# A change to a kernel

A Trainium2 kernel in Tile. Each change is traced through the code before it is run; then its result is given, and at the end why.

## The inputs

From the reference program:

~~~python
D_MODEL = 1024
BATCH = 1
SEQ = 512
DEPTH = 1
A_HEADS = 8
A_KV_HEADS = 2
A_HEAD_DIM = 64
WINDOW = 128
BLOCK = 128
B_HEADS = 8
B_NOPE_DIM = 64
B_ROPE_DIM = 32
B_V_DIM = 64
B_Q_RANK = 768
B_KV_RANK = 256
ROPE_THETA = 10000.0
N_GROUPS = 4
EXPERTS_PER_GROUP = 8
N_EXPERTS = N_GROUPS * EXPERTS_PER_GROUP
EXPERT_FF = 256
TOP_K_IN_GROUP = 2
LN_EPS = 1e-5
RMS_EPS = 1e-6
DEEPNORM_ALPHA = (2 * DEPTH) ** 0.25
DEEPNORM_BETA = (8 * DEPTH) ** -0.25
A_Q_COLS = A_HEADS * A_HEAD_DIM
A_KV_COLS = A_KV_HEADS * A_HEAD_DIM
A_WIDTH = A_HEADS * A_HEAD_DIM
B_WIDTH = B_HEADS * B_V_DIM
MIX_WIDTH = A_WIDTH + B_WIDTH
IN_SPLITS = (A_Q_COLS,
             A_Q_COLS + A_KV_COLS,
             A_Q_COLS + 2 * A_KV_COLS,
             A_Q_COLS + 2 * A_KV_COLS + B_Q_RANK,
             A_Q_COLS + 2 * A_KV_COLS + B_Q_RANK + B_KV_RANK)
IN_COLS = A_Q_COLS + 2 * A_KV_COLS + B_Q_RANK + B_KV_RANK + B_ROPE_DIM
NEG_BIG = -1e30
_drawn_inputs = setup_inputs
def setup_inputs(seed: int = 0) -> dict:
    key = jax.random.key(seed)
    ks = jax.random.split(key, 26)
    L, D = DEPTH, D_MODEL
    f32 = jnp.float32
    def nrm(k, shape, scale):
        return jax.random.normal(k, shape, f32) * scale
    offs = jax.random.randint(ks[1], (BATCH, 1), 0, 4096, dtype=jnp.int32)
    positions = jnp.arange(SEQ, dtype=jnp.int32)[None, :] + offs
    return {
        "x": nrm(ks[0], (BATCH, SEQ, D), 1.0),
        "positions": positions,
        "ln_emb_g": 1.0 + nrm(ks[2], (D,), 0.02),
        "ln_emb_b": nrm(ks[3], (D,), 0.02),
        "w_in": nrm(ks[4], (L, D, IN_COLS), D ** -0.5),
        "a_sink": nrm(ks[5], (L, A_HEADS), 1.0),
        "q_a_norm_g": 1.0 + nrm(ks[6], (L, B_Q_RANK), 0.02),
        "w_q_b": nrm(ks[7], (L, B_Q_RANK, B_HEADS * (B_NOPE_DIM + B_ROPE_DIM)), B_Q_RANK ** -0.5),
        "kv_a_norm_g": 1.0 + nrm(ks[8], (L, B_KV_RANK), 0.02),
        "w_kv_b": nrm(ks[9], (L, B_KV_RANK, B_HEADS * (B_NOPE_DIM + B_V_DIM)), B_KV_RANK ** -0.5),
        "out_norm_a_g": 1.0 + nrm(ks[10], (L, A_WIDTH), 0.02),
        "out_norm_b_g": 1.0 + nrm(ks[11], (L, B_WIDTH), 0.02),
        "w_out": nrm(ks[12], (L, MIX_WIDTH, D), MIX_WIDTH ** -0.5 * DEEPNORM_BETA),
        "ln_attn_g": 1.0 + nrm(ks[13], (L, D), 0.02),
        "ln_attn_b": nrm(ks[14], (L, D), 0.02),
        "w_group": nrm(ks[15], (L, D, N_GROUPS), D ** -0.5),
        "b_group": nrm(ks[16], (L, N_GROUPS), 0.01),
        "w_expert": nrm(ks[17], (L, D, N_EXPERTS), D ** -0.5),
        "b_expert": nrm(ks[18], (L, N_EXPERTS), 0.01),
        "w_gate": nrm(ks[19], (L, N_EXPERTS, D, EXPERT_FF), D ** -0.5),
        "w_up": nrm(ks[20], (L, N_EXPERTS, D, EXPERT_FF), D ** -0.5),
        "w_down": nrm(ks[21], (L, N_EXPERTS, EXPERT_FF, D), EXPERT_FF ** -0.5 * DEEPNORM_BETA),
        "ln_ffn_g": 1.0 + nrm(ks[22], (L, D), 0.02),
        "ln_ffn_b": nrm(ks[23], (L, D), 0.02),
    }
def setup_inputs(seed=0):
    import zlib
    import numpy as np
    out = dict(_drawn_inputs(seed))
    spreads = {}
    factors = {'a_sink': 8.0,
     'q_a_norm_g': 5.322,
     'kv_a_norm_g': 4.053,
     'out_norm_a_g': 42.89,
     'out_norm_b_g': 45.474,
     'b_group': 27.894,
     'b_expert': 8.0,
     'ln_ffn_g': 22.529,
     'ln_ffn_b': 23.212}
    for name, (base, spread) in spreads.items():
        noise = np.random.default_rng([zlib.crc32(name.encode()), seed]).standard_normal(out[name].shape)
        drawn = base * np.exp(spread * noise) if base else spread * noise
        out[name] = __import__('jax').numpy.asarray(drawn.astype(out[name].dtype))
    for name, factor in factors.items():
        out[name] = (out[name] * factor).astype(out[name].dtype)
    return out
~~~

## The kernel

This version passes the check below. Parts that the changes do not touch are left out, as marked.

~~~python
from collections import deque
from contextlib import ExitStack
import numpy as np
import concourse.bass as bass
import concourse.bacc as bacc
import concourse.tile as tile
from concourse.bass import ds
from concourse import mybir
from concourse.bass_utils import run_bass_kernel_spmd
F32 = mybir.dt.float32
F32R = mybir.dt.float32r
BF16 = mybir.dt.bfloat16
I32 = mybir.dt.int32
U32 = mybir.dt.uint32
AF = mybir.ActivationFunctionType
ALU = mybir.AluOpType
AX = mybir.AxisListType
P = 128
S = 512
D = 1024
NT = S // P
NK = D // P
H = 8
NE = 32
FF = 256
CAP = 64
NCOMB = 2
LN_EPS = 1e-5
RMS_EPS = 1e-6
ALPHA = 2.0 ** 0.25
BIG = 1e30
C_ID = 0
C_IOTA = C_ID + 128
C_TOK = C_IOTA + CAP
C_DESC = C_TOK + NT
C_CAPS = C_DESC + NE
C_KEEP = C_CAPS + 7
C_MASK = C_KEEP
C_TRI = C_MASK + 384
C_INVA = C_TRI + 128
C_INVB = C_INVA + 32
C_N = C_INVB + 16
# ... lines 43 to 58 left out
def f32v(ap):
    return ap.bitcast(F32)
def build(tc, A, out, dbg=None):
    nc = tc.nc
    V, SC, PO, PE, SY = nc.vector, nc.scalar, nc.gpsimd, nc.tensor, nc.sync
    top = ExitStack()
    def pool(stack, name, bufs=1, side="left", space=None):
        if space is None:
            return stack.enter_context(tc.tile_pool(name=name, bufs=bufs, side=side, reuse_waits="tile"))
        return stack.enter_context(tc.tile_pool(name=name, bufs=bufs, space=space, reuse_waits="tile"))
    def dump(name, ap):
        if dbg is not None and name in dbg:
            SY.dma_start(out=dbg[name], in_=ap)
    yd = nc.dram_tensor("moe_rows", (2 * S, D), F32, kind="Internal").ap()
    side = deque()
    def tick(width=1):
        for g in list(side)[:width]:
            try:
                next(g)
            except StopIteration:
                side.remove(g)
    with top:
# ... lines 81 to 83 left out
        z = [hp.tile([P, D], F32, name=f"z{t}") for t in range(NT)]
        Mb = [hp.tile([P, NE], BF16, name=f"Mb{t}") for t in range(NT)]
        cnti = hp.tile([P, NE // 2 + 1], I32, name="cnti")
        cmb = [hp.tile([P, NE, 3], F32R, name=f"cmb{t}") for t in range(NT)]
        posm = [hp.tile([P, NE], F32, name=f"posm{t}") for t in range(NT)]
        m1 = pool(top, "m1")
        qall = m1.tile([P, NT, H, P], F32R, name="qall", tag="gu2")
        kall = m1.tile([P, 2, 2, S], F32R, name="kall", tag="dn2")
        vas = ExitStack()
        vap = pool(vas, "va")
        va0 = vap.tile([P, NT, P], F32, name="va0")
# ... lines 95 to 101 left out
        cst = cp.tile([P, C_KEEP], F32, name="cst")
        xs = []
        def load_x(t):
            x_ = lp.tile([P, D], F32, name="xt", bufs=3)
            for i in range(2):
                SY.dma_start(out=x_[:, 512 * i:512 * i + 512], in_=A["x"][0, t * P:(t + 1) * P, 512 * i:512 * i + 512])
            xs.append(x_)
        def bvec(pl, src, n, name):
            t = pl.tile([P, n], F32, name=name)
            SY.dma_start(out=t, in_=src.partition_broadcast(P))
            return t
# ... lines 113 to 116 left out
        def chunk_load(pieces):
            n = sum(w for _, w in pieces)
            hs = []
            for kk in range(2):
                wf = wp.tile([P, 4, 512], F32, name="wf", bufs=2)
# ... lines 122 to 127 left out
                wh = wp.tile([P, 4, 512], F32R, name="wh", bufs=2)
                wl = wp.tile([P, 4, 512], F32R, name="wl", bufs=2)
# ... lines 130 to 132 left out
        ident = cst[:, C_ID:C_ID + P]
# ... lines 134 to 137 left out
        mhalf = cp.tile([P, 4], F32, name="mhalf")
        V.memset(mhalf, -0.5)
        def rsqrt(dst, src, mul, eps, post=None):
            n = dst.shape[-1]
            t = small.tile([P, n], F32, name="rsq_t")
            V.tensor_scalar(t, src, mul, eps, ALU.mult, ALU.add)
            if post is None:
                PO.tensor_tensor(dst, t, mhalf[:, :n], ALU.pow)
            else:
                t2 = small.tile([P, n], F32, name="rsq_t2")
                PO.tensor_tensor(t2, t, mhalf[:, :n], ALU.pow)
                V.tensor_scalar(dst, t2, post, None, ALU.mult)
        def ln_stats(src):
            st = small.tile([P, 2, 6], F32, name="ln_st")
            for i in range(2):
                V.bn_stats(st[:, i, :], src[:, 512 * i:512 * i + 512])
            mv = small.tile([P, 2], F32, name="ln_mv")
            V.bn_aggr(mv, st.rearrange("p a b -> p (a b)"))
            rs = small.tile([P, 1], F32, name="ln_rs")
            rsqrt(rs, mv[:, 1:2], 1.0, LN_EPS)
            return mv, rs
        def layer_norm(src, dst, g, b, tmp, parts=1):
            mv, rs = ln_stats(src)
            w = D // parts
            for i in range(parts):
                sl = slice(w * i, w * i + w)
                V.scalar_tensor_tensor(tmp[:, sl], src[:, sl], mv[:, 0:1], g[:, sl], ALU.subtract, ALU.mult)
                V.scalar_tensor_tensor(dst[:, sl], tmp[:, sl], rs, b[:, sl], ALU.mult, ALU.add)
        def split(src, hi, lo, ev=None):
            SC.copy(hi, src)
            (ev or V).tensor_tensor(lo, src, f32v(hi), ALU.subtract)
        def mm3(ps, ah, al, bh, bl, first, last):
            PE.matmul(ps, ah, bh, start=first, stop=False)
            PE.matmul(ps, ah, bl, start=False, stop=False)
            PE.matmul(ps, al, bh, start=False, stop=last)
        ps = pool(top, "ps", bufs=1, space=bass.MemoryType.PSUM)
        def pmm():
            return ps.tile([P, 512], F32, name="pmm", bufs=2)
        def pwo():
            return ps.tile([P, 512], F32, name="pwo", bufs=2)
        def ptr(dt=F32):
            return ps.tile([P, 512], dt, name="ptr", bufs=2)
        def pac():
            return ps.tile([P, 512], F32, name="pac", bufs=1)
        over = []
        def psd(kind):
            tag = {"sum": "pwo", "turn": "ptr" if over else "psd", "logit": "pac" if over else "psd"}.get(kind, "psd")
            return ps.tile([P, 512], F32, name="psd", tag=tag, bufs=2 if tag in ("ptr", "pwo") else 1)
        flip = [0]
        def pproj():
            flip[0] += 1
            return pwo() if flip[0] % 2 else pmm()
        hth = hpl.tile([P, NK, S], F32R, name="hth")
        htl = hpl.tile([P, NK, S], F32R, name="htl")
        chunks = []
        for t in range(NT):
# ... lines 194 to 197 left out
            tmp = lp.tile([P, D], F32, name="lnt")
# ... lines 199 to 212 left out
        cst2 = tp.tile([P, C_N - C_INVA], F32, name="cst2")
        SY.dma_start(out=cst2, in_=A["cst"][:, C_INVA:])
        posi = tp.tile([P, NT], I32, name="posi")
        SY.dma_start(out=posi, in_=A["positions"][0].rearrange("(t p) -> p t", p=P))
        posf = tp.tile([P, NT], F32, name="posf")
        V.tensor_copy(posf, posi)
        NF = 48
        ang = tp.tile([P, NT, NF], F32, name="ang")
# ... lines 221 to 223 left out
        kf = tp.tile([P, NT, NF], F32, name="kf")
        MAGIC = 12582912.0
# ... lines 226 to 234 left out
        hpi = tp.tile([P, 1], F32, name="hpi")
        V.memset(hpi, float(np.pi / 2))
        sn = tp.tile([P, NT, NF], F32, name="sn")
        cs = tp.tile([P, NT, NF], F32, name="cs")
        SC.activation(sn, ang, AF.Sin)
        V.scalar_tensor_tensor(ang, ang, -1.0, ang, ALU.mult, ALU.max)
        SC.activation(cs, ang, AF.Sin, bias=hpi, scale=-1.0)
        def rope_tab(o, n, mul, nm):
            ct = cqp.tile([P, NT, 2, n], F32, name=f"ct{nm}")
            st = cqp.tile([P, NT, 2, n], F32, name=f"st{nm}")
            for j in range(2):
                V.tensor_scalar(ct[:, :, j, :], cs[:, :, o:o + n], mul, None, ALU.mult)
                V.tensor_scalar(st[:, :, j, :], sn[:, :, o:o + n], mul if j else -mul, None, ALU.mult)
            return ct, st
# ... lines 249 to 251 left out
        def rope(dst, src, tab, t, nh, n, scr, scale=None):
            ct, st = tab
            w = 2 * n
            t1 = scr.tile([P, nh, w], F32, name="rp1")
            t2 = scr.tile([P, nh, w], F32, name="rp2")
# ... lines 257 to 272 left out
        rbias = cp.tile([P, 36], F32, name="rbias")
        SY.dma_start(out=rbias[:, 0:4], in_=A["b_group"][0].partition_broadcast(P))
        SY.dma_start(out=rbias[:, 4:36], in_=A["b_expert"][0].partition_broadcast(P))
        gq = cp.tile([P, 6], F32, name="gq")
        gkv = cp.tile([P, 2], F32, name="gkv")
        goa = cp.tile([P, 4], F32, name="goa")
        gob = cp.tile([P, 4], F32, name="gob")
# ... lines 280 to 283 left out
        identr = cqp.tile([P, P], F32R, name="identr")
        V.tensor_copy(identr, ident)
        zr = tp.tile([P, D], F32, name="zr")
# ... lines 287 to 290 left out
        cth = cqp.tile([P, 8, S], F32R, name="cth")
        ctl = cqp.tile([P, 8, S], F32R, name="ctl")
        ssq = [cqp.tile([P, 4], F32, name=f"ssq{t}") for t in range(NT)]
        rq = [cqp.tile([P, 2], F32, name=f"rq{t}") for t in range(NT)]
        krr = [cqp.tile([P, 32], F32, name=f"krr{t}") for t in range(NT)]
# ... lines 296 to 298 left out
        def chunk(ch):
            n, hs = ch
            for t in range(NT):
                pp = pproj()
                for k in range(NK):
                    wh, wl = hs[k // 4]
                    mm3(pp[:, :n], hth[:, k, t * P:(t + 1) * P], htl[:, k, t * P:(t + 1) * P],
                        wh[:, k % 4, :n], wl[:, k % 4, :n], k == 0, k == NK - 1)
                yield t, pp
        def low_rank(t, pp, kk):
            cq_ = scr.tile([P, 512], F32, name="cqt")
            SC.copy(cq_, pp)
            pt = ptr()
            for k in range(4):
                PE.transpose(pt[:, k * P:(k + 1) * P], cq_[:, k * P:(k + 1) * P], ident)
            o = (slice(None), slice(4 * kk, 4 * kk + 4), slice(t * P, (t + 1) * P))
            split(pt.rearrange("p (a b) -> p a b", a=4), cth[o], ctl[o])
        for t, pp in chunk(chunks[0]):
            jk = scr.tile([P, 512], BF16, name="junk")
            SC.activation(jk, pp, AF.Square, accum_out=ssq[t][:, 0:1])
            low_rank(t, pp, 0)
        for t, pp in chunk(chunk_load([(1280, 512)])):
            for j in range(2):
                jk = scr.tile([P, 512], BF16, name="junk")
# ... lines 323 to 328 left out
        for t, pp in chunk(chunk_load([(1792, 32), (512, 256)])):
            rope(krr[t].unsqueeze(1), pp[:, 0:32].unsqueeze(1), tabb, t, 1, 16, scr)
            kr_ = scr.tile([P, 2, 64], F32, name="kar")
            rope(kr_, pp[:, 32:160].rearrange("p (a b) -> p a b", a=2), tabk, t, 2, 32, scr)
            SC.copy(va0[:, t], pp[:, 160:288])
            k2 = scr.tile([P, 2, 2, 2, 64], F32R, name="ka2")
# ... lines 335 to 345 left out
        for t, pp in chunk(chunk_load([(0, 512)])):
            qr_ = scr.tile([P, H, 64], F32, name="qar")
            rope(qr_, pp.rearrange("p (a b) -> p a b", a=H), tabq, t, H, 32, scr)
            q2 = scr.tile([P, H, 2, 64], F32R, name="qa2")
# ... lines 350 to 360 left out
        kth = bp.tile([96, H, S], F32R, name="kth")
        ktl = bp.tile([96, H, S], F32R, name="ktl")
        qth = bp.tile([96, H, S], F32R, name="qth")
        qtl = bp.tile([96, H, S], F32R, name="qtl")
        vb = [bp.tile([P, H, 64], F32, name=f"vb{t}") for t in range(NT)]
# ... lines 366 to 368 left out
        def wprep(dram, g, nk, c0, n):
            hi = w2.tile([P, 6, 384], F32R, name="w2h", bufs=1)
            lo = w2.tile([P, 6, 384], F32R, name="w2l", bufs=1)
            hi, lo = [x_.rearrange("p a b -> p (a b)")[:, :nk * n]
                      .rearrange("p (a b) -> p a b", a=nk) for x_ in (hi, lo)]
            for k in range(nk):
                wf = w2.tile([P, 512], F32, name="wf2", bufs=3)
                SY.dma_start(out=wf[:, :n], in_=dram[k * P:(k + 1) * P, c0:c0 + n])
                SC.activation(hi[:, k, :], wf[:, :n], AF.Copy, scale=g[:, k:k + 1])
                V.scalar_tensor_tensor(lo[:, k, :], wf[:, :n], g[:, k:k + 1], f32v(hi[:, k, :]),
                                       ALU.mult, ALU.subtract)
            return hi, lo
        def heads(src, hi, lo, c, t):
            pt = ptr()
            for i in range(4):
                PE.transpose(pt[:96, i * P:(i + 1) * P], src[:, i, :], ident)
            o = (slice(None), slice(4 * c, 4 * c + 4), slice(t * P, (t + 1) * P))
            split(pt[:96].rearrange("p (a b) -> p a b", a=4), hi[o], lo[o])
        for c in range(2):
            wh, wl = wprep(A["w_kv_b"][0], gkv, 2, 512 * c, 512)
            for t in range(NT):
                ts_ = slice(t * P, (t + 1) * P)
                kt_ = scr.tile([P, 4, 96], F32, name="ktok")
# ... lines 392 to 401 left out
        for c in range(2):
            wh, wl = wprep(A["w_q_b"][0], gq, 6, 384 * c, 384)
            for t in range(NT):
                ts_ = slice(t * P, (t + 1) * P)
                qt_ = scr.tile([P, 4, 96], F32, name="qtok")
# ... lines 407 to 417 left out
        woh = m2.tile([P, 4, D], F32R, name="wobh", tag="h2h")
        wol = m2.tile([P, 4, D], F32R, name="wobl", tag="gu0")
# ... lines 420 to 423 left out
        va = scr.tile([P, NT, P], F32, name="va", bufs=1)
        PO.tensor_copy(va, va0)
        mask = scr.tile([P, 384], F32, name="mask", bufs=1)
        SY.dma_start(out=mask, in_=A["cst"][:, C_MASK:C_MASK + 384])
        def wout(hi, lo, r0, g, stage):
            for k in range(4):
                wf = stage(k)
                SY.dma_start(out=wf, in_=A["w_out"][0, r0 + k * P:r0 + (k + 1) * P, :])
                SC.activation(hi[:, k, :], wf, AF.Copy, scale=g[:, k:k + 1])
                V.scalar_tensor_tensor(lo[:, k, :], wf, g[:, k:k + 1], f32v(hi[:, k, :]), ALU.mult, ALU.subtract)
            return hi, lo
        def finish(t, po, wo):
            woh, wol = wo
            oh = fin.tile([P, 4, P], F32R, name="aoh", bufs=2)
            ol = fin.tile([P, 4, P], F32R, name="aol", bufs=2)
            split(po.rearrange("p (a b) -> p a b", a=4), oh, ol)
            sq = fin.tile([P, 4, P], F32, name="asq")
            SC.activation(sq.rearrange("p a b -> p (a b)"), po, AF.Square)
            s1 = fin.tile([P, P], F32, name="asum")
            V.tensor_reduce(s1, sq.rearrange("p a b -> p b a"), AX.X, ALU.add)
            yield
            for c in range(2):
                pp = pwo()
                for k in range(4):
                    mm3(pp, oh[:, k, :], ol[:, k, :], woh[:, k, 512 * c:512 * c + 512],
                        wol[:, k, 512 * c:512 * c + 512], k == 0, k == 3)
                    if k == 1:
                        if c == 0:
                            sp = psd("sum")
                            PE.matmul(sp[:, 0:1], s1, iota1[:, 0:1], start=True, stop=True)
                            rr = small.tile([P, 1], F32, name="rr")
# ... lines 455 to 459 left out
        def normed(pr, den, n, eng):
            rc = small.tile([P, 1], F32, name="rc")
            V.reciprocal(rc, den)
            eng.tensor_scalar(pr[:, :n], pr[:, :n], rc, None, ALU.mult)
            return pr
        def scores_b(t, h):
            sp = pmm()
            ts_ = slice(t * P, (t + 1) * P)
            mm3(sp, qth[:, h, ts_], qtl[:, h, ts_], kth[:, h, :], ktl[:, h, :], True, True)
            nm = small.tile([P, 1], F32, name="bnm")
            V.tensor_reduce(nm, sp, AX.X, ALU.max, negate=True)
            pr = scr.tile([P, S + 1], F32, name="pr", bufs=3)
            den = small.tile([P, 1], F32, name="den")
            SC.activation(pr[:, :S], sp, AF.Exp, bias=nm, accum_out=den)
            return normed(pr, den, S, V if h % 2 else PO)
        def scores_a(t, h):
# ... lines 476 to 482 left out
            sm = scr.tile([P, 385], F32, name="sm", bufs=2)
            nm = small.tile([P, 1], F32, name="anm")
# ... lines 485 to 487 left out
            pr = scr.tile([P, S + 1], F32, name="pr", bufs=3)
            den = small.tile([P, 1], F32, name="den")
            SC.activation(pr[:, :nk + 1], sm[:, :nk + 1], AF.Exp, bias=nm, scale=-1.0, accum_out=den)
            return normed(pr, den, nk, V)
        def probs_t(pr, n, ev):
            pt = ptr()
            for k in range(n):
                PE.transpose(pt[:, k * P:(k + 1) * P], pr[:, k * P:(k + 1) * P], ident)
            pT = scr.tile([P, S], F32, name="pT", bufs=3)
            ev(pT[:, :n * P], pt[:, :n * P])
            return pT
        def attend(units, done, hook=lambda i: None, width=lambda i: 1, boost=lambda i: ExitStack(), evs=(SC.copy, V.tensor_copy)):
            prs, pts = {}, {}
            n = len(units)
            for i in range(n + 3):
                with boost(i):
# ... lines 504 to 508 left out
                    if i >= 4 and i % 2 == 0:
# ... lines 510 to 513 left out
                        for k in range(nk):
                            for j, h in enumerate((h0, h1)):
                                PE.matmul(po[64 * j:64 * j + 64, h0 // 2 * P:h0 // 2 * P + P], vfn(k0 + k, h),
                                          pp[j][:, k * P:(k + 1) * P], start=(k == 0), stop=(k == nk - 1))
# ... lines 518 to 521 left out
        wob = wout(woh, wol, 512, gob, lambda k: bp.tile([P, D], F32, name="wfo", bufs=2))
        attend([(t, h, scores_b, lambda k, h: vb[k][:, h, :], 0, NT) for t in range(NT) for h in range(H)],
               lambda t, po: side.append(finish(t, po, wob)))
        bst.close()
        vas.close()
# ... lines 527 to 529 left out
        def src(w, e):
            w = w[0, ds(e, 1)] if not isinstance(e, int) else w[0, e:e + 1]
            return w.rearrange("o (p k) f -> p (o k) f", p=P)
        def load_gu(e, slot):
            gu = pieces[slot][0].tile([P, 2, 8, FF], F32, name=f"w_gu{slot}", tag=f"gu{slot}")
            for k, nm in enumerate(("w_gate", "w_up")):
                SY.dma_start(out=gu[:, k], in_=src(A[nm], e))
            return gu
        def load_dn(e, slot):
            dn = pieces[slot][1].tile([P, 2, D], F32, name=f"w_dn{slot}", tag=f"dn{slot}")
            SY.dma_start(out=dn, in_=src(A["w_down"], e))
            return dn
        def load_pair(e0, slots):
            gu1 = load_gu(e0 + 1, slots[1])
            dn0, dn1 = [load_dn(e0 + i, slots[i]) for i in range(2)]
            gu0 = load_gu(e0, slots[0])
            return (gu0, dn0), (gu1, dn1)
# ... lines 547 to 549 left out
        woah = wop.tile([P, 4, D], F32R, name="woah")
        woal = wop.tile([P, 4, D], F32R, name="woal")
        wf3 = m6.tile([P, 4, D], F32, name="wf3", tag="gu3")
        woa = wout(woah, woal, 0, goa, lambda k: wf3[:, k])
        lngb = m6.tile([P, 2, D], F32, name="lngb", tag="dn3")
        for i, nm in enumerate(("ln_attn_g", "ln_attn_b")):
            SY.dma_start(out=lngb[:, i], in_=A[nm][0].partition_broadcast(P))
        lg2, lb2 = lngb[:, 0], lngb[:, 1]
        wr = rp_.tile([P, NK, 36], F32, name="wr")
        SY.dma_start(out=wr[:, :, 0:4], in_=A["w_group"][0].rearrange("(k p) g -> p k g", p=P))
        SY.dma_start(out=wr[:, :, 4:36], in_=A["w_expert"][0].rearrange("(k p) g -> p k g", p=P))
        trif = rp_.tile([P, P], F32, name="trif")
        SY.dma_start(out=trif, in_=A["cst"][:, C_TRI:C_TRI + P])
        tri = rp_.tile([P, P], BF16, name="tri")
        V.tensor_copy(tri, trif)
        onesb = rp_.tile([P, P], BF16, name="onesb")
        V.memset(onesb, 1.0)
        def rt_(n, nm):
            return rp_.tile([P, n], F32, name=nm, bufs=2)
        def first(vals, n, mx, nm, other=None):
            c_ = rt_(n, f"fc{n}")
            V.scalar_tensor_tensor(c_, vals, mx, desc[:, NE - n:], ALU.is_equal, ALU.mult)
            m_ = rt_(1, f"fm{n}")
            V.tensor_reduce(m_, c_, AX.X, ALU.max)
            o_ = rt_(n, nm)
            if other is None:
                V.tensor_scalar(o_, c_, m_, None, ALU.is_equal)
            else:
                V.tensor_scalar(o_, c_, m_, other, ALU.is_lt, ALU.mult)
            return o_
        h2 = {}
        sel0, wk = [], []
        wait = 3
        def count(t):
            pc = psd("count")
            for u in range(t):
                PE.matmul(pc[:, 0:NE], onesb, Mb[u], start=(u == 0), stop=False)
            PE.matmul(pc[:, 0:NE], tri, Mb[t], start=(t == 0), stop=True)
            V.scalar_tensor_tensor(posm[t], pc[:, 0:NE], 1.0, Mb[t], ALU.add, ALU.mult)
        def finish_a(t, po):
            yield from finish(t, po, woa)
            if t == NT - 1:
                als.close()
                wk.append(pool(top, "work2", bufs=2))
            if t == 0:
                h2["h"] = m2.tile([P, NT, D], F32R, name="h2hi", tag="h2h")
            last = t == NT - 1
            dump(f"za{t}", z[t])
            mv, rs = ln_stats(z[t])
            if last:
                zt, hT = [[wk[0].tile([P, 512], F32, name=nm, tag="xT", bufs=8) for _ in range(2)] for nm in ("zt", "h2T")]
            else:
                zt = rp_.tile([P, 2, 512], F32, name="zt", bufs=1)
                hT = rp_.tile([P, 2, 512], F32, name="h2T", bufs=1)
                zt, hT = [[x_[:, i] for i in range(2)] for x_ in (zt, hT)]
            if t == 0:
                nb = small.tile([P, 1], F32, name="ln_nb")
                V.scalar_tensor_tensor(nb, mv[:, 0:1], -1.0, rs, ALU.mult, ALU.mult)
            for i in range(2):
                sl = slice(512 * i, 512 * i + 512)
                if t == 0:
                    SC.activation(zt[i], z[t][:, sl], AF.Identity, scale=rs, bias=nb)
                    V.tensor_tensor(zt[i], zt[i], lg2[:, sl], ALU.mult)
                    PO.tensor_tensor(zt[i], zt[i], lb2[:, sl], ALU.add)
                else:
                    V.scalar_tensor_tensor(zt[i], z[t][:, sl], mv[:, 0:1], lg2[:, sl], ALU.subtract, ALU.mult)
                    V.scalar_tensor_tensor(zt[i], zt[i], rs, lb2[:, sl], ALU.mult, ALU.add)
            h2l[t] = hp.tile([P, D], F32R, name=f"h2l{t}", tag=f"z{t}")
            for _ in range(wait):
                yield
            for i in range(2):
                pt = psd("turn")
                for k in range(4):
                    PE.transpose(pt[:, k * P:(k + 1) * P], zt[i][:, k * P:(k + 1) * P], ident)
                (V.tensor_copy if last and i else SC.copy)(hT[i], pt)
            for i in range(2):
                sl = slice(512 * i, 512 * i + 512)
                hh = h2["h"][:, t, sl]
                SC.copy(hh, zt[i])
                PO.tensor_tensor(h2l[t][:, sl], zt[i], f32v(hh), ALU.subtract)
            yield
            pl = psd("logit")
            for k in range(NK):
                PE.matmul(pl[:, 0:36], hT[k // 4][:, k % 4 * P:k % 4 * P + P], wr[:, k, :], start=(k == 0), stop=(k == NK - 1))
            lgt = rp_.tile([P, 36], F32, name="lgt", bufs=2)
            V.tensor_tensor(lgt, pl[:, 0:36], rbias, ALU.add)
            yield
            gl, el = lgt[:, 0:4], lgt[:, 4:36]
            gm = rt_(1, "gm")
            V.tensor_reduce(gm, gl, AX.X, ALU.max)
            G = first(gl, 4, gm, "G", -BIG)
            em = rt_(NE, "em")
            V.tensor_tensor(em.rearrange("p (a b) -> p a b", a=4), el.rearrange("p (a b) -> p a b", a=4),
                            G.unsqueeze(2).to_broadcast([P, 4, 8]), ALU.add)
            mm = rt_(8, "mm")
            V.max(mm, em)
            mi = rp_.tile([P, 8], U32, name="mi", bufs=2)
            V.max_index(mi, mm, em)
            mf = rt_(2, "mf")
            V.tensor_scalar(mf, mi[:, 0:2], 1.0, None, ALU.add)
            M1, M2 = rt_(NE, "M1"), rt_(NE, "M2")
            V.tensor_scalar(M1, iota1[:, :NE], mf[:, 0:1], None, ALU.is_equal)
            V.scalar_tensor_tensor(Mb[t], iota1[:, :NE], mf[:, 1:2], M1, ALU.is_equal, ALU.add)
            yield
            if last:
                for u in range(NT):
                    count(u)
# ... lines 657 to 662 left out
            e2 = rt_(1, "e2")
            V.tensor_tensor(e2, mm[:, 1:2], mm[:, 0:1], ALU.subtract)
            SC.activation(e2, e2, AF.Exp)
            dn = rt_(1, "dn")
            V.scalar_tensor_tensor(dn, e2, 1.0, gs_, ALU.add, ALU.mult)
            w2 = rt_(2, "w2")
            V.reciprocal(w2[:, 0:1], dn)
            V.tensor_tensor(w2[:, 1:2], w2[:, 0:1], e2, ALU.mult)
            V.tensor_scalar(M2, iota1[:, :NE], mf[:, 1:2], None, ALU.is_equal)
            V.scalar_tensor_tensor(cmb[t][:, :, 0], M2, 512.0, toks[:, t:t + 1].to_broadcast([P, NE]),
                                   ALU.mult, ALU.add)
            wc = rt_(NE, "wc")
            V.tensor_scalar(wc, M1, w2[:, 0:1], None, ALU.mult)
            V.scalar_tensor_tensor(wc, M2, w2[:, 1:2], wc, ALU.mult, ALU.add)
            V.tensor_copy(cmb[t][:, :, 1], wc)
            V.tensor_tensor(cmb[t][:, :, 2], wc, f32v(cmb[t])[:, :, 1], ALU.subtract)
            if last:
                pn = psd("count")
                for u in range(NT):
                    PE.matmul(pn[:, 0:NE], onesb, Mb[u], start=(u == 0), stop=(u == NT - 1))
                pm_ = rt_(NE // 2, "pm")
                V.tensor_reduce(pm_, pn[:, 0:NE].rearrange("p (a b) -> p a b", b=2), AX.X, ALU.max)
                ge_ = rp_.tile([P, NE // 2, 7], F32, name="pge", bufs=1)
                V.tensor_tensor(ge_, pm_.unsqueeze(2).to_broadcast([P, NE // 2, 7]),
                                caps.unsqueeze(1).to_broadcast([P, NE // 2, 7]), ALU.is_gt)
                cf = rt_(NE // 2 + 1, "cf")
                V.tensor_reduce(cf[:, 0:NE // 2], ge_, AX.X, ALU.add)
                V.tensor_reduce(cf[:, NE // 2:], cf[:, 0:NE // 2], AX.X, ALU.max)
                V.tensor_copy(cnti, cf)
        def select(pos):
            sel = []
            for t in range(NT):
                n = pos[t].shape[-1]
                sl = wk[0].tile([P, 4, CAP], F32R, name="sel", bufs=8)
                V.tensor_tensor(sl[:, :n], pos[t].unsqueeze(2).to_broadcast([P, n, CAP]),
                                iota1.unsqueeze(1).to_broadcast([P, n, CAP]), ALU.is_equal)
                sel.append(sl.rearrange("p a b -> p (a b)")[:, :n * CAP])
            return sel
        def select_two(p):
            return select([posm[t][:, 2 * p:2 * p + 4] for t in range(NT)])
        def gather_first(sel, xT):
            pgs = [ps.tile([P, 2, 4 * CAP], F32, name="pg0", tag=tg, bufs=2) for tg in ("pmm", "pmm", "pwo", "pwo")]
            for ts in (range(NT - 1), (NT - 1,)):
                for j2, pg in enumerate(pgs):
                    for jj in range(2):
                        j = 2 * j2 + jj
                        for t in ts:
                            PE.matmul(pg[:, jj], h2["h"][:, t, j::8], sel[t], start=(t == 0 and jj == 0), stop=False)
                            PE.matmul(pg[:, jj], h2l[t][:, j::8], sel[t], start=False, stop=(t == NT - 1 and jj == 1))
            for j2, pg in enumerate(pgs):
                x_ = wk[0].tile([P, 2, 4 * CAP], F32, name="xT", bufs=8)
                (SC.copy if j2 % 2 else V.tensor_copy)(x_, pg)
                xT.append(x_)
        h2l = {}
        units = []
        for t in range(NT):
            k0, k1 = max(0, t - 1), min(NT, t + 2)
            units += [(t, h, scores_a, lambda k, h: va[:, k, 64 * (h // 4):64 * (h // 4) + 64], k0, k1 - k0)
                      for h in range(H)]
        def hook(i):
            if i == 12:
                h2["w0"] = load_pair(0, (0, 1))
                h2["gu3"] = load_gu(3, 3)
        attend(units, lambda t, po: side.append(finish_a(t, po)), hook, lambda i: 2,
               lambda i: tc.high_priority(200), (SC.copy, SC.copy))
        over.append(1)
        while side:
# ... lines 730 to 734 left out
        m7 = pool(top, "m7", side="right")
        pieces.update({4: (m7, m7), 5: (m5, m5)})
        RING = 6
        def gather(sel, xT):
            n = sel[0].shape[-1]
            for j2 in range(4):
                x_ = wk[0].tile([P, 2, 4 * CAP], F32, name="xT", bufs=8)
                pg = ps.tile([P, 2, 4 * CAP], F32, name="p_g", tag="pmm", bufs=2)
                for jj in range(2):
                    j = 2 * j2 + jj
                    for t in range(NT):
                        PE.matmul(pg[:, jj, :n], h2["h"][:, t, j::8], sel[t], start=(t == 0), stop=False)
                        PE.matmul(pg[:, jj, :n], h2l[t][:, j::8], sel[t], start=False, stop=(t == NT - 1))
                (SC.copy if j2 % 2 else V.tensor_copy)(x_[:, :, :n], pg[:, :, :n])
                xT.append(x_)
                yield
        def places(sel, cm):
            pi = ps.tile([P, 512], F32, name="p_i", tag="psd", bufs=1)
            for t in range(NT):
                PE.matmul(pi[:, 0:6], sel[t], cm[t].rearrange("p a b -> p (a b)"), start=(t == 0), stop=(t == NT - 1))
            pis = wk[0].tile([P, 6], F32, name="pis", bufs=2)
            V.tensor_copy(pis, pi[:, 0:6])
            row = wk[0].tile([P, 1], F32, name="row", bufs=3)
            wsl = wk[0].tile([P, 1], F32, name="wsl", bufs=3)
            for i in range(2):
                hs = slice(64 * i, 64 * i + 64)
                V.tensor_copy(row[hs], pis[hs, 3 * i:3 * i + 1])
                V.tensor_tensor(wsl[hs], pis[hs, 3 * i + 1:3 * i + 2], pis[hs, 3 * i + 2:3 * i + 3], ALU.add)
            return row, wsl
        def rows(row):
            idx = wk[0].tile([P, 1], I32, name="idx", bufs=6)
            tt = wk[0].tile([P, 1], F32, name="idt", bufs=3)
            V.tensor_scalar(tt, row, 0.0, 4096.0, ALU.is_equal, ALU.mult)
            V.scalar_tensor_tensor(idx, row, -1.0, tt, ALU.add, ALU.add)
            return idx
        def hidden(xT, ws, q=0, meanwhile=lambda i: None):
            pg = ps.tile([P, 2, FF], F32, name="p_gu", tag="ptr", bufs=2)
            for j in range(8):
                for i in range(2):
                    PE.matmul(pg[64 * i:64 * i + 64], xT[j // 2][:, j % 2, 64 * (2 * q + i):64 * (2 * q + i) + 64],
                              ws[i][0][:, :, j, :], start=(j == 0), stop=(j == 7))
            hid = wk[0].tile([P, FF], F32, name="hid", bufs=1)
            SC.activation(hid, pg[:, 0, :], AF.Silu)
            V.tensor_tensor(hid, hid, pg[:, 1, :], ALU.mult)
            meanwhile(0)
            pt = ps.tile([P, 4, P], F32, name="p_t", tag="pac", bufs=1)
            for j in range(2):
                PE.transpose(pt[:, j, :], hid[:, j::2], ident)
            hT = wk[0].tile([P, 2, P], F32, name="hidT", bufs=1)
            V.tensor_copy(hT, pt[:, :2])
            meanwhile(1)
            return hT
        def down(hT, ws, put):
            for n in range(2):
                py = ps.tile([P, 512], F32, name="p_y", tag="pwo", bufs=2)
                for j in range(2):
                    for i in range(2):
                        PE.matmul(py[64 * i:64 * i + 64, :], hT[:, j, 64 * i:64 * i + 64],
                                  ws[i][1][:, j, 512 * n:512 * n + 512], start=(j == 0), stop=(j == 1))
                put(slice(512 * n, 512 * n + 512), py)
        def scatter(hT, ws, place, slot):
            y = pieces[slot][0].tile([P, D], F32, name="y", tag=f"gu{slot}")
            row, wsl = place
            idx = rows(row)
            def put(sl, py):
                if sl.start:
                    SC.mul(y[:, sl], py, wsl)
                else:
                    V.tensor_scalar(y[:, sl], py, wsl, None, ALU.mult)
            down(hT, ws, put)
            PO.indirect_dma_start(out=yd, out_offset=bass.IndirectOffsetOnAxis(ap=idx[:, :1], axis=0),
                                  in_=y, in_offset=None, bounds_check=2 * S - 1, oob_is_err=False)
        def slots(p):
            return (2 * p) % RING, (2 * p + 1) % RING
        NP = NE // 2
        ND = NP - NCOMB
        gu2, dn2 = load_gu(2, 2), load_dn(2, 2)
        gu5, dn5 = load_gu(5, 5), load_dn(5, 5)
        dn3 = load_dn(3, 3)
        dn4, gu4 = load_dn(4, 4), load_gu(4, 4)
        ws = {0: h2["w0"], 1: ((gu2, dn2), (h2["gu3"], dn3)), 2: ((gu4, dn4), (gu5, dn5))}
        with tc.manual_schedule(engines={PE.engine, SY.engine}):
            sel, xT = sel0, xT0
            for p in range(ND):
                q = p % 2
                if q == 0:
                    if p:
                        sel, xT = nsel, nxT
                    nsel, nxT = select_two(p + 2), []
                    g = gather(nsel, nxT)
                pl = []
                def meanwhile(i):
                    next(g)
                    if i == 0:
                        pl.append(places([s_[:, P * q:P * q + P] for s_ in sel], [cmb[t][:, 2 * p:2 * p + 2] for t in range(NT)]))
                hT = hidden(xT, ws[p], q, meanwhile)
                scatter(hT, ws[p], pl[0], slots(p)[0])
                if p + 3 < NP:
                    e, (s0, s1) = 2 * p + 6, slots(p + 3)
                    gu1 = load_gu(e + 1, s1)
                    if p:
                        ws[p + 2] = ((load_gu(e - 2, slots(p + 2)[0]), ws[p + 2][0]), ws[p + 2][1])
                    dn0, dn1 = load_dn(e, s0), load_dn(e + 1, s1)
                    ws[p + 3] = (dn0, (gu1, dn1))
            ws[NP - 1] = ((load_gu(NE - 2, slots(NP - 1)[0]), ws[NP - 1][0]), ws[NP - 1][1])
        free = slots(ND - 1)
        nmax = nc.values_load(cnti[0:1, NP:NP + 1], min_val=0, max_val=S // CAP)
        with tc.If(nmax > 0):
            with tc.For_i(0, NP) as p_:
                more = nc.values_load(cnti[0:1, ds(p_, 1)], min_val=0, max_val=S // CAP)
                off = wk[0].tile([P, 1], F32, name="off", bufs=1)
                V.memset(off, 0.0)
                with tc.For_i(0, more) as r_:
                    V.tensor_scalar(off, off, float(CAP), None, ALU.add)
                    pos2, cmb2 = [], []
                    for t in range(NT):
                        a_ = wk[0].tile([P, 2], F32, name=f"pos2{t}", bufs=1)
                        V.tensor_copy(a_, posm[t][:, ds(p_ * 2, 2)])
                        V.tensor_scalar(a_, a_, off, None, ALU.subtract)
                        b_ = wk[0].tile([P, 2, 3], F32R, name=f"cmb2{t}", bufs=1)
                        V.tensor_copy(b_, f32v(cmb[t])[:, ds(p_ * 2, 2)])
                        pos2.append(a_)
                        cmb2.append(b_)
                    sel2 = select(pos2)
                    xT2 = []
                    for _ in gather(sel2, xT2):
                        pass
                    w_ = load_pair(p_ * 2, free)
                    scatter(hidden(xT2, w_), w_, places(sel2, cmb2), free[0])
        def ring(slot, part, shape, dt, nm):
            pl = pieces[slot][0 if part == "gu" else 1]
            return pl.tile(shape, dt, name=nm, tag=f"{part}{slot}")
        top.enter_context(tc.manual_schedule(engines={V.engine, SC.engine, SY.engine, PE.engine, PO.engine}))
        s0, s1 = free
        rows0 = ring(s0, "gu", [P, NT, D], F32, "rows0")
        rows1 = ring(s1, "gu", [P, NT, D], F32, "rows1")
        gb = ring(s0, "dn", [P, 2, D], F32, "gb3")
        for i, nm in enumerate(("ln_ffn_g", "ln_ffn_b")):
            SY.dma_start(out=gb[:, i], in_=A[nm][0].partition_broadcast(P))
        for t in range(NT):
            for k, r in enumerate((rows0, rows1)):
                SY.dma_start(out=r[:, t], in_=yd[S * k + t * P:S * k + (t + 1) * P, :])
        ids = wk[0].tile([P, 4, P], F32R, name="ids", tag="xT", bufs=8)
        idr, iah, ial = [ids[:, i] for i in range(3)]
        V.tensor_copy(idr, ident)
        V.tensor_scalar(iah, ident, ALPHA, None, ALU.mult)
        V.scalar_tensor_tensor(ial, ident, ALPHA, f32v(iah), ALU.mult, ALU.subtract)
        def last_places(p, sel):
            se = [s_[:, P * (p % 2):P * (p % 2) + P] for s_ in sel]
            wsl = places(se, [cmb[t][:, 2 * p:2 * p + 2] for t in range(NT)])[1]
            pt = ps.tile([P, S], F32R, name="p_t", tag="pac", bufs=1)
            for t in range(NT):
                PE.transpose(pt[:, t * P:(t + 1) * P], se[t], idr)
            sT = wk[0].tile([P, S], F32R, name="sT", tag="xT", bufs=8)
            SC.copy(sT, f32v(pt))
            return sT, wsl
        def weighted(p, place, hT, y2):
            wsl = place[1]
            def put(sl, py):
                n = sl.start // 512
                SC.activation(y2[0][n], py, AF.Copy, scale=wsl)
                V.scalar_tensor_tensor(y2[1][n], py, wsl, f32v(y2[0][n]), ALU.mult, ALU.subtract)
            down(hT, ws[p], put)
            return place[0], y2
        def halves(t):
            return [[t[:, k, 512 * n:512 * n + 512] for n in range(2)] for k in range(2)]
        parts = []
        pzs = {}
        tags = {(0, 0): "pmm", (0, 1): "pmm", (1, 0): "psd", (1, 1): "ptr", (2, 0): "ptr", (2, 1): "pac",
                (3, 0): "pwo", (3, 1): "pwo"}
        def pz_res(t, n):
            tg = tags[t, n]
            pzs[t, n] = ps.tile([P, 512], F32, name="pz", tag=tg, bufs=1 if tg in ("psd", "pac") else 2)
            sl = slice(512 * n, 512 * n + 512)
            for k, (a_, b_) in enumerate(((iah, h2["h"][:, t]), (iah, h2l[t]), (ial, h2["h"][:, t]))):
                PE.matmul(pzs[t, n], a_, b_[:, sl], start=(k == 0), stop=False)
        def pz_part(t, n, i, last=False):
            sT, y2 = parts[i]
            for k in range(2):
                PE.matmul(pzs[t, n], sT[:, t * P:(t + 1) * P], y2[k][n], start=False, stop=last and k == 1)
        early = ((0, 0), (0, 1), (1, 0))
        sel, xT = nsel, nxT
        pls = [last_places(ND, sel), last_places(ND + 1, sel)]
        hT = hidden(xT, ws[ND], 0, lambda i: pz_res(*early[i]))
        y2 = ring(slots(ND)[0], "gu", [P, 2, D], F32R, "y2")
        parts.append(weighted(ND, pls[0], hT, halves(y2)))
        def meanwhile(i):
            if i:
                return
            pz_res(*early[2])
            for tn in early:
                pz_part(*tn, 0)
        hT = hidden(xT, ws[ND + 1], 1, meanwhile)
        y2 = ring(slots(ND + 1)[0], "gu", [P, 2, D], F32R, "y2")
        pz_res(1, 1)
        pz_part(1, 1, 0)
        parts.append(weighted(ND + 1, pls[1], hT, halves(y2)))
        for t in range(NT):
            for n in range(2):
                if t == 0:
                    pz_res(2, n)
                    pz_part(2, n, 0)
                if t == 3:
                    pz_res(t, n)
                    pz_part(t, n, 0)
            for n in range(2):
                pz_part(t, n, 1, True)
        for t in range(NT):
            PO.tensor_tensor(rows0[:, t], rows0[:, t], rows1[:, t], ALU.add)
        st = [[small.tile([P, n], F32, name=f"st{t}{i}", bufs=1) for i, n in enumerate((2, 1, 1, 1, 1))] for t in range(NT)]
        for i in range(NT + 2):
            if i < NT:
                sm, nm, sq, rs, nb = st[i]
                for n in range(2):
                    rw = rows0[:, i, 512 * n:512 * n + 512]
                    V.tensor_tensor_reduce(rw, pzs[i, n], rw, 1.0, 0.0, ALU.add, ALU.add, sm[:, n:n + 1])
                V.tensor_scalar(nm, sm[:, 0:1], sm[:, 1:2], -1.0 / D, ALU.add, ALU.mult)
                jk = wk[0].tile([P, D], BF16, name="jk", tag="xT", bufs=8)
                SC.activation(jk, rows0[:, i], AF.Square, bias=nm, accum_out=sq)
            if 1 <= i <= NT:
                t = i - 1
# ... lines 956 to 958 left out
                for n in range(2):
                    sl = slice(512 * n, 512 * n + 512)
                    SC.activation(rows1[:, t, sl], rows0[:, t, sl], AF.Identity, scale=rs, bias=nb)
            if 2 <= i:
                t = i - 2
                for n in range(2):
                    sl = slice(512 * n, 512 * n + 512)
                    V.tensor_tensor(rows1[:, t, sl], rows1[:, t, sl], gb[:, 0, sl], ALU.mult)
                    (V if t == NT - 1 or n else PO).tensor_tensor(rows1[:, t, sl], rows1[:, t, sl], gb[:, 1, sl], ALU.add)
                    SY.dma_start(out=out[0, t * P:(t + 1) * P, sl], in_=rows1[:, t, sl])
_INS = ["x", "positions", "ln_emb_g", "ln_emb_b", "w_in", "a_sink", "q_a_norm_g", "w_q_b", "kv_a_norm_g", "w_kv_b",
        "out_norm_a_g", "out_norm_b_g", "w_out", "ln_attn_g", "ln_attn_b", "w_group", "b_group", "w_expert",
        "b_expert", "w_gate", "w_up", "w_down", "ln_ffn_g", "ln_ffn_b"]
def kernel(**inputs):
    nc = bacc.Bacc("TRN2", target_bir_lowering=False, num_devices=1)
    arrays, aps = {}, {}
    for name in _INS:
        a = np.ascontiguousarray(inputs[name])
        arrays[f"in_{name}"] = a
        aps[name] = nc.dram_tensor(f"in_{name}", a.shape, mybir.dt.from_np(a.dtype), kind="ExternalInput").ap()
    c = shape_constants()
    arrays["cst"] = c
    aps["cst"] = nc.dram_tensor("cst", c.shape, F32, kind="ExternalInput").ap()
    out = nc.dram_tensor("out", (1, S, D), F32, kind="ExternalOutput").ap()
    with tile.TileContext(nc, schedule_with_timeline_sim=True) as tc:
        build(tc, aps, out)
    r = run_bass_kernel_spmd(nc, [arrays], core_ids=[0])
    return r.results[0]["out"]
~~~

## The check

Each version is built for the chip and then run in the instruction-level simulator with its race detector on. The run must end, and the outputs must be finite and agree with the reference within bounds. A version can fail by a data race, a semaphore race, a deadlock, NaN or inf, wrong values, a read of memory that it has not written, or a refusal by the build. The simulator fills memory that was never written with NaN and refuses most reads of bytes that still belong to an earlier tile. Tile gives a tile its slot at its first write; tiles of one tag take their slots in the order in which the code first writes them, while other ready work may be reordered; a deadlock over slots is found when the kernel is built.

## Change 1, to the kernel above

~~~diff
--- before.py
+++ after.py
@@ -738,14 +738,17 @@
         def gather(sel, xT):
             n = sel[0].shape[-1]
             for j2 in range(4):
-                x_ = wk[0].tile([P, 2, 4 * CAP], F32, name="xT", bufs=8)
+                o = j2 * n % (4 * CAP)
+                if o == 0:
+                    xw = wk[0].tile([P, 2, 4 * CAP], F32, name="xT", bufs=8)
+                x_ = xw[:, :, o:o + n]
                 pg = ps.tile([P, 2, 4 * CAP], F32, name="p_g", tag="pmm", bufs=2)
                 for jj in range(2):
                     j = 2 * j2 + jj
                     for t in range(NT):
                         PE.matmul(pg[:, jj, :n], h2["h"][:, t, j::8], sel[t], start=(t == 0), stop=False)
                         PE.matmul(pg[:, jj, :n], h2l[t][:, j::8], sel[t], start=False, stop=(t == NT - 1))
-                (SC.copy if j2 % 2 else V.tensor_copy)(x_[:, :, :n], pg[:, :, :n])
+                (SC.copy if j2 % 2 else V.tensor_copy)(x_, pg[:, :, :n])
                 xT.append(x_)
                 yield
         def places(sel, cm):
@@ -813,6 +816,16 @@
         dn3 = load_dn(3, 3)
         dn4, gu4 = load_dn(4, 4), load_gu(4, 4)
         ws = {0: h2["w0"], 1: ((gu2, dn2), (h2["gu3"], dn3)), 2: ((gu4, dn4), (gu5, dn5))}
+        def last_places(p, sel):
+            se = [s_[:, P * (p % 2):P * (p % 2) + P] for s_ in sel]
+            wsl = places(se, [cmb[t][:, 2 * p:2 * p + 2] for t in range(NT)])[1]
+            pt = ps.tile([P, S], F32, name="p_t", tag="pac", bufs=1)
+            for t in range(NT):
+                PE.transpose(pt[:, t * P:(t + 1) * P], f32v(se[t]), ident)
+            sT = wk[0].tile([P, S], F32R, name="sT", tag="xT", bufs=8)
+            SC.copy(sT, pt)
+            return sT, wsl
+        pls = []
         with tc.manual_schedule(engines={PE.engine, SY.engine}):
             sel, xT = sel0, xT0
             for p in range(ND):
@@ -827,6 +840,8 @@
                     next(g)
                     if i == 0:
                         pl.append(places([s_[:, P * q:P * q + P] for s_ in sel], [cmb[t][:, 2 * p:2 * p + 2] for t in range(NT)]))
+                    if i and p == ND - 1:
+                        pls.extend(last_places(u, nsel) for u in (ND, ND + 1))
                 hT = hidden(xT, ws[p], q, meanwhile)
                 scatter(hT, ws[p], pl[0], slots(p)[0])
                 if p + 3 < NP:
@@ -874,20 +889,6 @@
         for t in range(NT):
             for k, r in enumerate((rows0, rows1)):
                 SY.dma_start(out=r[:, t], in_=yd[S * k + t * P:S * k + (t + 1) * P, :])
-        ids = wk[0].tile([P, 4, P], F32R, name="ids", tag="xT", bufs=8)
-        idr, iah, ial = [ids[:, i] for i in range(3)]
-        V.tensor_copy(idr, ident)
-        V.tensor_scalar(iah, ident, ALPHA, None, ALU.mult)
-        V.scalar_tensor_tensor(ial, ident, ALPHA, f32v(iah), ALU.mult, ALU.subtract)
-        def last_places(p, sel):
-            se = [s_[:, P * (p % 2):P * (p % 2) + P] for s_ in sel]
-            wsl = places(se, [cmb[t][:, 2 * p:2 * p + 2] for t in range(NT)])[1]
-            pt = ps.tile([P, S], F32R, name="p_t", tag="pac", bufs=1)
-            for t in range(NT):
-                PE.transpose(pt[:, t * P:(t + 1) * P], se[t], idr)
-            sT = wk[0].tile([P, S], F32R, name="sT", tag="xT", bufs=8)
-            SC.copy(sT, f32v(pt))
-            return sT, wsl
         def weighted(p, place, hT, y2):
             wsl = place[1]
             def put(sl, py):
@@ -902,43 +903,40 @@
         pzs = {}
         tags = {(0, 0): "pmm", (0, 1): "pmm", (1, 0): "psd", (1, 1): "ptr", (2, 0): "ptr", (2, 1): "pac",
                 (3, 0): "pwo", (3, 1): "pwo"}
-        def pz_res(t, n):
-            tg = tags[t, n]
-            pzs[t, n] = ps.tile([P, 512], F32, name="pz", tag=tg, bufs=1 if tg in ("psd", "pac") else 2)
-            sl = slice(512 * n, 512 * n + 512)
-            for k, (a_, b_) in enumerate(((iah, h2["h"][:, t]), (iah, h2l[t]), (ial, h2["h"][:, t]))):
-                PE.matmul(pzs[t, n], a_, b_[:, sl], start=(k == 0), stop=False)
-        def pz_part(t, n, i, last=False):
+        def pz_part(t, n, i, first, last):
             sT, y2 = parts[i]
+            if first:
+                tg = tags[t, n]
+                pzs[t, n] = ps.tile([P, 512], F32, name="pz", tag=tg, bufs=1 if tg in ("psd", "pac") else 2)
             for k in range(2):
-                PE.matmul(pzs[t, n], sT[:, t * P:(t + 1) * P], y2[k][n], start=False, stop=last and k == 1)
-        early = ((0, 0), (0, 1), (1, 0))
+                PE.matmul(pzs[t, n], sT[:, t * P:(t + 1) * P], y2[k][n], start=first and k == 0, stop=last and k == 1)
+        def resid(t):
+            for h in (h2["h"][:, t], h2l[t]):
+                V.scalar_tensor_tensor(rows0[:, t], f32v(h), ALPHA, rows0[:, t], ALU.mult, ALU.add)
         sel, xT = nsel, nxT
-        pls = [last_places(ND, sel), last_places(ND + 1, sel)]
-        hT = hidden(xT, ws[ND], 0, lambda i: pz_res(*early[i]))
+        hT = hidden(xT, ws[ND])
         y2 = ring(slots(ND)[0], "gu", [P, 2, D], F32R, "y2")
         parts.append(weighted(ND, pls[0], hT, halves(y2)))
         def meanwhile(i):
-            if i:
-                return
-            pz_res(*early[2])
-            for tn in early:
-                pz_part(*tn, 0)
+            if i == 0:
+                for tn in ((0, 0), (0, 1), (1, 0)):
+                    pz_part(*tn, 0, True, False)
+            else:
+                resid(0)
         hT = hidden(xT, ws[ND + 1], 1, meanwhile)
         y2 = ring(slots(ND + 1)[0], "gu", [P, 2, D], F32R, "y2")
-        pz_res(1, 1)
-        pz_part(1, 1, 0)
+        pz_part(1, 1, 0, True, False)
         parts.append(weighted(ND + 1, pls[1], hT, halves(y2)))
+        for t in range(1, NT):
+            resid(t)
         for t in range(NT):
             for n in range(2):
                 if t == 0:
-                    pz_res(2, n)
-                    pz_part(2, n, 0)
+                    pz_part(2, n, 0, True, False)
                 if t == 3:
-                    pz_res(t, n)
-                    pz_part(t, n, 0)
+                    pz_part(t, n, 0, True, False)
             for n in range(2):
-                pz_part(t, n, 1, True)
+                pz_part(t, n, 1, False, True)
         for t in range(NT):
             PO.tensor_tensor(rows0[:, t], rows0[:, t], rows1[:, t], ALU.add)
         st = [[small.tile([P, n], F32, name=f"st{t}{i}", bufs=1) for i, n in enumerate((2, 1, 1, 1, 1))] for t in range(NT)]
~~~

### Trace

1. The hunks, in order.
- `gather`: allocates `xw` (tag `xT`, 8 bufs) only when `o = j2 * n % 256` is 0, and hands out column slices.
- `last_places` moves ahead of the pair loop. Its PSUM tile becomes F32 (tag `pac`), and it transposes `f32v(se[t])` with `ident`. `pls` starts empty.
- `meanwhile` of the loop: at `i == 1`, `p == ND - 1`, calls `last_places` for pairs 14 and 15.
- `ids` (tag `xT`) with `idr`, `iah`, `ial` is removed.
- `pz_res` goes; `pz_part` allocates and opens the bank; `resid(t)` adds ALPHA times the two halves of h into `rows0` on V.
- The closing sequence is rewritten to match.

2. `gather` by hand. In the pair loop `sel[0].shape[-1]` is 4*64 = 256: `o` is 0 for j2 = 0..3, giving four tiles and `x_ = xw[:, :, 0:256]`. In the overflow loop n = 128: `o` = 0, 128, 0, 128, giving two tiles, each filled by a V copy and an SC copy in disjoint columns. `xw` is a generator local, so it survives `yield`. `hidden` with q = 0 reads columns `64 * i` to `64 * i + 64`, below 128, through `xT[j // 2]` with four entries. Every byte read has been written.

3. Does the generator run dry? `g` is made at p = 12 (q = 0). `next(g)` runs twice at p = 12 and twice at p = 13: four yields, no StopIteration. At p = 13, i = 1 the fourth `nxT` tile is written before `last_places` starts.

4. Slots of tag `xT` at that point. Eight slots: four of the group for pairs 12/13, four of `nxT`. sT14 and sT15 need two of the first group. Its last readers are the `PE.matmul(pg[64 * i...` of `hidden` at p = 13, issued ahead of `meanwhile(1)` on PE, and those matmuls wait on nothing from `last_places`. The two writes therefore get their slots.

5. Does the overflow loop still fit? Live across `tc.If` are four `nxT` plus two sT, six. `gather` there takes two more: eight. With four unpacked tiles the total would be ten, so the packing is what makes room. Every buffer of this tag is 2 KiB ([P,2,256] F32, [P,512] F32R, [P,1024] BF16), so size does not change.

6. Small tags. `wsl` has bufs=3. At p = 13 the order is wsl13, wsl14, wsl15, then `scatter(13)` reads wsl13. wsl15 takes wsl12's slot, whose readers are `SC.mul` and `V.tensor_scalar` in scatter 12, earlier in code. In the overflow loop wsl14 and wsl15 are live and one is needed: three. Rows of pairs 14 and 15 have no reader after their writes, so `row` is freer still; row13 is read by `rows` and stays in its own slot until then. `pis` (bufs=2) dies inside `places`.

7. PSUM in `last_places`. `pac` has one buffer: `hidden`'s `pt` is read by `V.tensor_copy(hT, pt[:, :2])` before `meanwhile(1)`; then pt14, `SC.copy(sT, pt)`, pt15, its copy. `psd` passes pi13, pi14, pi15, each freed by the V copy into `pis`. PE follows code order here, while V and SC are not manually scheduled in this block. The copies that PE waits for need only earlier PE work and the slots of steps 4 and 6, so no cycle forms.

8. Operand types. `PE.transpose(pt[...], f32v(se[t]), ident)` has F32 for all three; the Trainium skill states that a transpose writes the input dtype, and output and input agree. The values are 0 or 1. `sT` is F32R, written by a ScalarE copy, which remains its producer for the later F32R matmul. `sel` values for pair p come from columns `P * (p % 2)`: 0 for 14, 128 for 15, and `cmb` columns 28:30 and 30:32. Right pairs. `nsel` was written at p = 12.

9. `sel` has 8 slots: after the move, no reader of `nsel` remains past the loop, so `select(pos2)` has its four without pressure.

10. Removed names. `idr`, `iah`, `ial` were read only in the old `last_places` and `pz_res`, and `iah` once more in making `ial`, as far as printed. Lines 956 to 958 are left out; they sit between statistics and the normalising activation, and no verdict is taken from them.

11. Are the accumulation groups complete? Opening calls (`first=True`): (0,0), (0,1), (1,0) in `meanwhile(0)` of pair 15; (1,1) after it; (2,0), (2,1) at t = 0; (3,0), (3,1) at t = 3. Eight in all. Each opens with `start` on k = 0 only, and closes with `pz_part(t, n, 1, False, True)` at its own t. `parts[0]` exists before the first opening and `parts[1]` before the closings. Each pz fills a 2 KiB bank alone, so the bank-wide clearing of bits by a first matmul harms no other group.

12. Banks for pz. `pmm` twice: gather's tiles were copied out. `psd`: pi15 was copied out. `ptr`: pairs 14 and 15 each took a `pg`, both read by Silu and the multiply before (1,1) and (2,0). `pac`: `hidden(15)`'s `pt` is copied before (2,1). `pwo`: the two `py` tiles of `down` are read by `weighted` on SC and V, in code before (3,n). No wait points forward.

13. Could `resid` stall manually ordered V? `resid(0)` comes after the `hT` copy of pair 15 and waits for the DMA into `rows0[:, 0]`. That DMA waits for `yd` scatters and the release of tag `gu2`, all issued earlier in code and needing no later V work. Time may be lost, but nothing waits in a circle.

14. Is `rows0` updated once per term? `resid(0)` and the loop `range(1, NT)` cover t = 0..3, two instructions each: ALPHA*hi, then ALPHA*lo. Both inputs are SBUF from partition 0, and output equals in1 exactly. The Pool add of `rows1` and `V.tensor_tensor_reduce` follow on the same tile, a tracked dependency across engines. The old matmuls gave iah*hi + iah*lo + ial*hi, which is the same quantity with one small product dropped. `h2l[t]` and `h2["h"]` are live, since their tags `z{t}` and `h2h` are not reallocated in the printed end.

15. Weighing. The riskiest new access is the write of sT into tag `xT` while both groups live there, held across the overflow loop; four + two + two = eight closes it, through `if o == 0:`. Second is `wsl` at exactly three, which also closes. No fault is left standing on the printed lines, so the forecast is a pass.

Verdict before the run: it passes the check (chance of passing: 89 in 100).

### Result

The version passed the check.

## Why change 1 passed

A near version deadlocked:

~~~text
DeadlockException: Deadlock detected!
Tile xT_5591 (needed by I-5521, BassTileConditionalBlock from kernel.py::856) is waiting for a slot of tag 'xT' (without tag= or offset=, a tile's tag is its name) of pool 'work2' (bufs=8); only 6 of that tag's slots are held (by sT_5461, sT_5481, xT_5279, xT_5316, xT_5385, xT_5422), but this control-flow block can't start until as many are free as its body uses.
If the tiles on a line above must be live at the same time, raise bufs= for their tag or give some of them another tag.
  line 980, in kernel: with tile.TileContext(nc, schedule_with_timeline_sim=True) as tc:
~~~

From that version to this one (the hunks that bear on the fault; 2 others are left out):

~~~diff
--- before.py
+++ after.py
@@ -739,5 +739,8 @@
             n = sel[0].shape[-1]
             for j2 in range(4):
-                x_ = wk[0].tile([P, 2, 4 * CAP], F32, name="xT", bufs=8)
+                o = j2 * n % (4 * CAP)
+                if o == 0:
+                    xw = wk[0].tile([P, 2, 4 * CAP], F32, name="xT", bufs=8)
+                x_ = xw[:, :, o:o + n]
                 pg = ps.tile([P, 2, 4 * CAP], F32, name="p_g", tag="pmm", bufs=2)
                 for jj in range(2):
@@ -746,5 +749,5 @@
                         PE.matmul(pg[:, jj, :n], h2["h"][:, t, j::8], sel[t], start=(t == 0), stop=False)
                         PE.matmul(pg[:, jj, :n], h2l[t][:, j::8], sel[t], start=False, stop=(t == NT - 1))
-                (SC.copy if j2 % 2 else V.tensor_copy)(x_[:, :, :n], pg[:, :, :n])
+                (SC.copy if j2 % 2 else V.tensor_copy)(x_, pg[:, :, :n])
                 xT.append(x_)
                 yield
~~~

The fragile place is tag `xT` of pool `work2` (`bufs=8`) across `with tc.If(nmax > 0):`. Moving `last_places` ahead of that block makes both `sT` tiles live through it, because `pz_part` reads them only afterwards. The four `nxT` tiles of pairs 14 and 15 live through it too. Six slots are therefore held when the block starts.

The near version's `gather` called `wk[0].tile` for every `j2`, so the block's body used four more: 6 + 4 = 10. Its message names those six holders and gives the rule that decides the case: the block "can't start until as many are free as its body uses". The holders' readers come after the block, so nothing could free a slot.

In this version `o = j2 * n % (4 * CAP)` with n = 128 is 0, 128, 0, 128. `if o == 0:` then allocates twice, and 6 + 2 = 8 just fits. The copy into `x_` fills only its own 128 columns, so the packed neighbour survives. In the pair loop n = 256, every `o` is 0 and there are still four tiles.

The kernel before the change also had four unpacked tiles in the block. It was protected because `last_places` ran after it: 4 + 4 = 8. The near version's deadlock came at build time, so no program existed.

On a chip. No chip run of this version is shown, and a pass in the simulator leaves that open.

The trace in hindsight. The forecast was right. Step 5 decided it: four `nxT` plus two `sT`, plus two packed tiles, is eight, and "With four unpacked tiles the total would be ten" is the near version's failure, foreseen in its numbers. Step 10 left lines 956 to 958 open; the pass settles that no name used there went missing. Step 13's wait of `resid(0)` on the load of `rows0` is settled as free of a cycle in this build and simulation.

To carry over. When tiles are produced ahead of a Tile control-flow block but read only after it, add them to the other held tiles of that tag that the block's body does not use and to every slot the block's body uses, and compare the sum with `bufs`, since the block can't start until as many are free as its body uses.
